# A change to a kernel

A Trainium2 kernel in raw Bass. Each change is traced through the code before it is run; then its result is given, and at the end why.

## The inputs

From the reference program:

~~~python
D_MODEL = 1024
BATCH = 1
SEQ = 1024
DEPTH = 1
D_MIX = D_MODEL
D_HGRN = D_MIX // 2
HGRN_HEAD_DIM = 128
HGRN_HEADS = D_HGRN // HGRN_HEAD_DIM
HGRN_CHUNK = 64
D_RG = D_MIX - D_HGRN
RG_BLOCKS = 8
RG_BLOCK_DIM = D_RG // RG_BLOCKS
CONV_WIDTH = 4
RG_C = 8.0
D_IN = 4 * D_HGRN + 2 * D_RG
N_GROUPS = 4
EXPERTS_PER_GROUP = 8
N_EXPERTS = N_GROUPS * EXPERTS_PER_GROUP
TOP_K = 2
D_EXPERT = D_MODEL // 2
MOE_BLOCK = 256
EPS = 1e-6
kernel_name = "hybrid_hgrn2_rglru_hmoe_block"
_drawn_inputs = setup_inputs
def setup_inputs(seed: int = 0) -> dict:
    key = jax.random.key(seed)
    ks = jax.random.split(key, 28)
    f32 = jnp.float32
    def nrm(k, shape, fan_in):
        return jax.random.normal(k, shape, f32) * (fan_in ** -0.5)
    def gain(k, n):
        return 1.0 + 0.05 * jax.random.normal(k, (DEPTH, n), f32)
    def small(k, shape):
        return 0.01 * jax.random.normal(k, shape, f32)
    u = jax.random.uniform(ks[17], (DEPTH, D_RG), f32, minval=0.9, maxval=0.999)
    s = u ** (1.0 / RG_C)
    rg_lambda = jnp.log(s) - jnp.log1p(-s)
    return {
        "x": jax.random.normal(ks[0], (BATCH, SEQ, D_MODEL), f32),
        "c": jax.random.normal(ks[1], (BATCH, D_MODEL), f32),
        "w_ada": 0.5 * nrm(ks[2], (DEPTH, D_MODEL, 6 * D_MODEL), D_MODEL),
        "b_ada": small(ks[3], (DEPTH, 6 * D_MODEL)),
        "g_pre_mix": gain(ks[4], D_MODEL),
        "g_post_mix": gain(ks[5], D_MODEL),
        "g_pre_ffn": gain(ks[6], D_MODEL),
        "g_post_ffn": gain(ks[7], D_MODEL),
        "w_in": nrm(ks[8], (DEPTH, D_MODEL, D_IN), D_MODEL),
        "hgrn_gamma": jax.random.normal(ks[9], (DEPTH + 1, D_HGRN), f32),
        "hgrn_norm_g": gain(ks[10], D_HGRN),
        "conv_w": nrm(ks[11], (DEPTH, CONV_WIDTH, D_RG), CONV_WIDTH),
        "conv_b": small(ks[12], (DEPTH, D_RG)),
        "rg_w_r": nrm(ks[13], (DEPTH, RG_BLOCKS, RG_BLOCK_DIM, RG_BLOCK_DIM), RG_BLOCK_DIM),
        "rg_b_r": small(ks[14], (DEPTH, D_RG)),
        "rg_w_i": nrm(ks[15], (DEPTH, RG_BLOCKS, RG_BLOCK_DIM, RG_BLOCK_DIM), RG_BLOCK_DIM),
        "rg_b_i": small(ks[16], (DEPTH, D_RG)),
        "rg_lambda": rg_lambda,
        "rg_norm_g": gain(ks[18], D_RG),
        "w_out": nrm(ks[19], (DEPTH, D_MIX, D_MODEL), D_MIX),
        "w_router_group": nrm(ks[20], (DEPTH, D_MODEL, N_GROUPS), D_MODEL),
        "b_router_group": small(ks[21], (DEPTH, N_GROUPS)),
        "w_router_expert": nrm(ks[22], (DEPTH, D_MODEL, N_EXPERTS), D_MODEL),
        "b_router_expert": small(ks[23], (DEPTH, N_EXPERTS)),
        "w1": nrm(ks[24], (DEPTH, N_EXPERTS, D_MODEL, D_EXPERT), D_MODEL),
        "w3": nrm(ks[25], (DEPTH, N_EXPERTS, D_MODEL, D_EXPERT), D_MODEL),
        "w2": nrm(ks[26], (DEPTH, N_EXPERTS, D_EXPERT, D_MODEL), D_EXPERT),
    }
def setup_inputs(seed=0):
    import zlib
    import numpy as np
    out = dict(_drawn_inputs(seed))
    spreads = {}
    factors = {'g_post_ffn': 4.133, 'rg_b_r': 8.0, 'rg_b_i': 8.0, 'b_router_group': 6.279}
    for name, (base, spread) in spreads.items():
        noise = np.random.default_rng([zlib.crc32(name.encode()), seed]).standard_normal(out[name].shape)
        drawn = base * np.exp(spread * noise) if base else spread * noise
        out[name] = __import__('jax').numpy.asarray(drawn.astype(out[name].dtype))
    for name, factor in factors.items():
        out[name] = (out[name] * factor).astype(out[name].dtype)
    return out
~~~

## The kernel

This version passes the check below. Parts that the changes do not touch are left out, as marked.

~~~python
import numpy as np
import concourse.bass as bass
from concourse import mybir
F32 = mybir.dt.float32
F32R = mybir.dt.float32r
I32 = mybir.dt.int32
ALU = mybir.AluOpType
ACT = mybir.ActivationFunctionType
AX = mybir.AxisListType
P = 128
D = 1024
T = 1024
KD = D // P
NT = T // P
HALF = 512
CH = 512
HEADS = 4
CT = CH // P
NG, EPG = 4, 8
NE = NG * EPG
FE = D // 2
KF = FE // P
NCHUNK = T // P
LEVELS = (2, 4, 8, 16, 32, 64)
N_OVER = (2 * T - NE) // P
N_BLOCKS = NE + N_OVER
EPS = 1e-6
UNUSED = 4096
PARAM = {}
# ... lines 30 to 34 left out
N_PARAM = _at
CONST = {}
# ... lines 37 to 41 left out
N_CONST = _at
MASK_BASE = P
# ... lines 44 to 46 left out
    def fill(name, ct, half):
        steps.append(("proj", name, ct, half))
# ... lines 49 to 61 left out
    def ada_step():
        u = next(ada, None)
        if pending:
            steps.append(("row", pending.pop(0)))
        if u is not None:
            steps.append(("ada", u))
            pending.append(u)
# ... lines 69 to 99 left out
STEPS = mixer_steps()
GROUPS = {s[1:]: n for n, s in enumerate([s for s in STEPS if s[0] == "proj"])}
LEVEL_ORDER = {s: n for n, s in enumerate([s for s in STEPS if s[0] in ("base", "level")])}
PIECES = ["xr", "yr", "q", "f", "iv", "gz"]
PIECE_COL = {"q": 0, "f": 512, "iv": 1024, "gz": 1536, "xr": 2048, "yr": 2560}
def build(nc, x, x_t, params, consts, masks, w_ada, mod_rows, w_in, w_r, w_i, w_out, w_route, w1, w3, w2, out):
    KB = 256
    ps = nc.alloc_psum_tensor("banks", [P, 8, HALF], F32)
    h2_rows = nc.dram_tensor("h2_rows", [T, D], F32).ap()
    y_rows = nc.dram_tensor("y_rows", [2 * T, D], F32).ap()
    mod_raw = nc.dram_tensor("mod_raw", [8, HALF], F32).ap()
    mod_done = nc.dram_tensor("mod_done", [8, HALF], F32).ap()
    arena = nc.alloc_sbuf_tensor("arena", [P, 207 * KB], F32)
    base = nc.sbuf_base - 207 * 1024
    def halves(name, kb, a, b):
        return nc.alloc_sbuf_tensor_at(name, [P, a, b], F32R, offset=base + int(kb * 1024))[:, :, :]
    drawn = {}
    def region(kb, cols, dtype=None):
        if (kb, cols) not in drawn:
            drawn[kb, cols] = nc.alloc_sbuf_tensor_at(f"buf_{len(drawn)}", [P, cols], F32, offset=base + int(kb * 1024))[:, :]
        a = drawn[kb, cols]
        return a if dtype is None else a.bitcast(dtype)
    def region3(kb, a, b):
        return region(kb, a * b).rearrange("p (a b) -> p a b", a=a)
    ring = [region3(kb, KD, HALF) for kb in (0, 16)]
    hT = region3(32, KD, T)
    fbuf = region3(64, HEADS, T)
    qbuf = region3(80, HEADS, T)
    kbuf = region3(96, HEADS, T)
    pbuf = region3(112, HEADS, T)
    vbuf = region3(128, NCHUNK, CH)
    gzbuf = region3(144, HEADS, T)
    rgbuf = region3(160, CT, T)
    t2buf = region3(176, HEADS, HALF)
    early = [region3(kb, KD, HALF) for kb in (64, 80, 128, 144)]
    sq = region3(96, 2, T)
    rbc = region(104, T)
    acc_early = region3(108, 2, HALF)
    gy = region3(128, CT, T)
    xc, rgate, igate, th = (region(112 + 4 * n, T) for n in range(4))
    k_nat, states = region3(32, 2, T), region3(40, 2, T)
    osq, orr = region3(48, 2, T), region3(56, 2, T)
    modbc = region(128, 4 * T).rearrange("p (a b) -> p a b", a=4)
    x1 = region(96, NT * T).rearrange("p (a b) -> p a b", a=NT)
    xtile = region3(176, 2, T)
    h2 = region3(32, 2, T)
    junk = region(88, T)
    h2T = region3(80, 2, T)
    x_ring = region3(176, 2, D)
    w_hi, w_lo = halves("w_hi", 144, 4, D), halves("w_lo", 160, 4, D)
    x_hi, x_lo = halves("x_hi", 128, 2, D), halves("x_lo", 136, 2, D)
# ... lines 151 to 155 left out
    smalls = region(184, 23 * KB)
    def small(cols, dtype=None):
        a = smalls[:, at[0]:at[0] + cols]
        at[0] += cols
        return a if dtype is None else a.bitcast(dtype)
    con = small(N_CONST)
    par = small(N_PARAM)
    msk_at = at[0]
    msk = small(MASK_BASE + 64 * len(LEVELS), I32)
    wrt = small(KD * 36).rearrange("p (a b) -> p a b", a=KD)
    bd_at = at[0]
    bd = small(2 * CT * P).rearrange("p (g c j) -> p g c j", g=2, c=CT)
    A1, SH1 = small(8), small(8)
    lb, omlb, cl = small(4), small(4), small(4)
    eps = small(1)
    cs = small(8)
    tiny = small(4 * 12).rearrange("p (a b) -> p a b", a=12)
    ptot = small(HEADS * 8).rearrange("p (a b) -> p a b", a=HEADS)
    ssq = small(3 * 8).rearrange("p (a b) -> p a b", a=3)
    rst = small(3 * 8).rearrange("p (a b) -> p a b", a=3)
    acc = small(2 * 256).rearrange("p (a b) -> p a b", a=2)
    ada_at = at[0]
    ada_half = small(KD * 256).rearrange("p (a b) -> p a b", a=KD)
    rowt = small(2 * 256).rearrange("p (a b) -> p a b", a=2)
    assert at[0] <= 23 * KB, at[0] / KB
    scratch = region(128, 4 * T)
# ... lines 182 to 185 left out
    def keep(cols, dtype=None):
        a = smalls[:, rat[0]:rat[0] + cols]
        rat[0] += cols
        assert rat[0] <= at[0]
        return a if dtype is None else a.bitcast(dtype)
# ... lines 191 to 203 left out
    def C(name, rows=P):
        o, n = CONST[name]
        return con[0:rows, o:o + n]
    def PR(name, i=None):
        o, n = PARAM[name]
        return par[:, o:o + n] if i is None else par[:, o + i:o + i + 1]
    ident, ones = C("ident"), C("ones")
    def sem(name):
        return nc.alloc_semaphore(name)
# ... lines 213 to 215 left out
    ld_early = [sem(f"ld_early{i}") for i in range(4)]
    ld_ring = [sem(f"ld_ring{i}") for i in range(2)]
    ld_ada = sem("ld_ada")
    ld_xt = [sem(f"ld_xtile{i}") for i in range(2)]
    ld_m = [sem(f"ld_expert{i}") for i in range(6)]
    ld_g = [sem(f"ld_gather{i}") for i in range(2)]
    (bd_zero, cs_ready, sq_ready, sq_summed, rms_ready, xs_ready, acc_ready, modc_ready, a1_ready, h_ready,
     proj_done, evac_done, conv_done, gate_mm, gates_ready, sqrt_in, sqrt_out, scan_done, gmul_done, rgsq_ready,
     rgsq_summed, rgrms_ready, ob_ready, row_mm, row_ready, row_sent, p_zero, prep_done, step_mm, merged, updated,
     kt_mm, kt_ready, ds_mm, st_ready, o_mm, osq_ready, os_mm, orr_ready, oa_ready, fix_ready, fix_sent,
     mix_mm, ss_ready, sd_ready, r1_ready, x1_ready, r2_ready, h2_ready, h2_sent, h2t_mm, h2t_ready, logit_mm,
     lg_ready, ex_ready, mm_ready, rank_mm, ab_ready, tab_mm, route_ready, dve_chain, act_chain, pool_chain,
     lbin_ready, lbexp_ready) = (sem(n) for n in
        ("bd_zero cs_ready sq_ready sq_summed rms_ready xs_ready acc_ready modc_ready a1_ready h_ready "
         "proj_done evac_done conv_done gate_mm gates_ready sqrt_in sqrt_out scan_done gmul_done rgsq_ready "
         "rgsq_summed rgrms_ready ob_ready row_mm row_ready row_sent p_zero prep_done step_mm merged updated "
         "kt_mm kt_ready ds_mm st_ready o_mm osq_ready os_mm orr_ready oa_ready fix_ready fix_sent "
         "mix_mm ss_ready sd_ready r1_ready x1_ready r2_ready h2_ready h2_sent h2t_mm h2t_ready logit_mm "
         "lg_ready ex_ready mm_ready rank_mm ab_ready tab_mm route_ready dve_chain act_chain pool_chain "
         "lbin_ready lbexp_ready").split())
    (xg_tr, xt_ready, sil_ready, g_ready, g_tr, ghi_ready, glo_ready, y_act, y_dve, hi_ready, lo_ready, w_used, xlo_ready, x_clear) = (sem(n) for n in
        "xg_tr xt_ready sil_ready g_ready g_tr ghi_ready glo_ready y_act y_dve hi_ready lo_ready w_used xlo_ready x_clear".split())
    y_sent = [sem(f"y_sent{i}") for i in range(2)]
    xidx_ready, sidx_ready = sem("xidx_ready"), sem("sidx_ready")
    (ld_ov, ov_x, ov_xtr, ov_hi, ov_lo, ov_used, ov_xhi, ov_xlo, ov_sil, ov_g, ov_gtr, ov_ghi, ov_glo,
     ov_ysb, ov_sent) = (sem(n) for n in
# ... lines 242 to 252 left out
    def chain_of(eng, s):
        count = [0]
        def link(ins):
            count[0] += 1
            ins.then_inc(s, 1)
            eng.wait_ge(s, count[0])
        return link
    passed = sem("passed")
    def stand(eng, s, value):
        eng.wait_ge(s, value)
        eng.sem_inc(passed, 1)
    def quarter(piece, r):
        return piece.rearrange("p a b -> p (a b)")[:, r * D:(r + 1) * D]
    def pairs(buf, m):
        return buf.rearrange("p (b two m) -> p b two m", two=2, m=m)
    def block_products(h, m):
        if m == 1:
            return fbuf[:, h, :]
        if m == 2:
            return t2buf[:, h, :]
        if m == P:
            return ptot[:, h, :]
        o = 512 - 1024 // m * 2
        return fbuf[:, h, o:o + T // m]
    def level_bank(s):
        n = LEVEL_ORDER[s]
        return 4 + 2 * (n % 2), max(n - 1, 0)
    block_cm = nc.Block()
    with block_cm as block:
# ... lines 282 to 370 left out
            def load_pair(i):
                if i >= 2:
                    sp.wait_ge(fin_b, i - 1)
                sp.dma_start(y_pair[:, i % 2, :, :], y_rows.rearrange("(j t) d -> t j d", j=2)[i * P:(i + 1) * P]).then_inc(ld_y[i % 2], 16)
# ... lines 375 to 383 left out
            for i in range(2):
                sp.wait_ge(o_sent[i], 16 * NT // 2)
        @block.gpsimd
        def _(pool):
            link = chain_of(pool, pool_chain)
            link(pool.memset(eps, EPS))
            pool.memset(bd.rearrange("p g c j -> p (g c j)"), 0.0).then_inc(bd_zero, 1)
            for u in range(16):
                if u:
                    pool.wait_ge(acc_ready, 4 + u)
                c = 4 * HALF + u * 256
                pool.dma_start(ada_half, ada_v[:, :, c:c + 256]).then_inc(ld_ada, 16)
                if u == 3:
                    pool.wait_ge(ob_ready, CT)
                    pool.memset(pbuf.rearrange("p a b -> p (a b)"), 0.0).then_inc(p_zero, 1)
            for i in range(NT):
                pool.wait_ge(h2_ready, i + 1)
                pool.dma_start(h2_rows[i * P:(i + 1) * P, :], h2[:, i % 2, :]).then_inc(h2_sent, 16)
                pool.wait_ge(h2_sent, 16 * (i + 1))
# ... lines 403 to 406 left out
            def gather(idx, dst, s):
                pool.indirect_dma_start(dst, None, h2_rows, bass.IndirectOffsetOnAxis(ap=idx, axis=0),
                                        bounds_check=T - 1, oob_is_err=False).then_inc(s, 16)
            def scatter(idx, s):
                pool.indirect_dma_start(y_rows, bass.IndirectOffsetOnAxis(ap=idx, axis=0), y_sb, None,
                                        bounds_check=2 * T - 1, oob_is_err=False).then_inc(s, 16)
            def gather_block(b, q, ring_used=True):
                if ring_used:
                    pool.wait_ge(xg_tr, b - 1)
                pool.tensor_copy(xidx[:, q:q + 1], ttab[:, bass.ds(b, 1)]).then_inc(xidx_ready, 1)
                stand(pool, xidx_ready, b + 1)
                gather(xidx[:, q:q + 1], x_ring[:, q, :], ld_g[q])
            def scatter_block(b, q):
                pool.wait_ge(y_act, b + 1)
                pool.wait_ge(y_dve, b + 1)
                pool.tensor_copy(sidx[:, q:q + 1], tbl[:, bass.ds(b, 1)]).then_inc(sidx_ready, 1)
                stand(pool, sidx_ready, b + 1)
                scatter(sidx[:, q:q + 1], y_sent[q])
# ... lines 425 to 447 left out
        def _(act):
            link = chain_of(act, act_chain)
            act.wait_ge(ld_par, 16)
            act.activation(cs, PR("c"), ACT.Silu).then_inc(cs_ready, 1)
            for k in range(KD):
                act.wait_ge(ld_x[k // 4], 16)
                if k >= 2:
                    act.wait_ge(sq_summed, k - 1)
                act.activation(sq[:, k % 2, :], hT[:, k, :], ACT.Square).then_inc(sq_ready, 1)
            act.wait_ge(lbin_ready, 1)
            act.activation(tiny[:, 0:3, :], tiny[:, 0:3, :], ACT.Exp).then_inc(lbexp_ready, 1)
            act.wait_ge(pool_chain, 1)
            act.wait_ge(sq_summed, KD)
            act.activation(rbc, ps[:, 0:2, :].rearrange("p a b -> p (a b)"), ACT.Sqrt, bias=eps, scale=1.0 / D).then_inc(rms_ready, 1)
            act.wait_ge(a1_ready, 1)
            for k in range(KD):
                act.wait_ge(xs_ready, k + 1)
                act.activation(hT[:, k, :], hT[:, k, :], ACT.Identity, bias=SH1[:, k:k + 1], scale=A1[:, k:k + 1]).then_inc(h_ready, 1)
            act.wait_ge(ld_bd, 64)
            n_row = 0
            for step in STEPS:
                kind = step[0]
                if kind == "proj":
                    _, name, a, half = step
# ... lines 472 to 492 left out
                elif kind == "gate":
                    ct = step[1]
                    act.wait_ge(gate_mm, ct + 1)
                    if ct:
                        act.wait_ge(scan_done, ct)
                    act.activation(rgate, ps[:, 4:6, :].rearrange("p a b -> p (a b)"), ACT.Sigmoid, bias=PR("br", ct)).then_inc(gates_ready, 1)
                    act.activation(igate, ps[:, 6:8, :].rearrange("p a b -> p (a b)"), ACT.Sigmoid, bias=PR("bi", ct)).then_inc(gates_ready, 1)
                    act.wait_ge(gates_ready, 4 * ct + 1)
                    act.activation(th, rgate, ACT.Tanh, scale=cl[:, ct:ct + 1]).then_inc(gates_ready, 1)
                    act.wait_ge(gates_ready, 4 * ct + 3)
                    act.activation(rgate, rgate, ACT.Exp, scale=cl[:, ct:ct + 1]).then_inc(gates_ready, 1)
                elif kind == "scan":
                    ct = step[1]
                    act.wait_ge(sqrt_in, ct + 1)
                    act.activation(xc, xc, ACT.Sqrt, scale=-1.0).then_inc(sqrt_out, 1)
                elif kind == "rg_norm":
                    act.wait_ge(scan_done, CT)
                    for ct in range(CT):
                        act.wait_ge(gmul_done, ct + 1)
                        if ct >= 2:
                            act.wait_ge(rgsq_summed, ct - 1)
                        act.activation((xc, rgate)[ct % 2], rgbuf[:, ct, :], ACT.Square).then_inc(rgsq_ready, 1)
                    act.wait_ge(rgsq_summed, CT)
                    act.activation(igate, ps[:, 4:6, :].rearrange("p a b -> p (a b)"), ACT.Sqrt, bias=eps, scale=1.0 / CH).then_inc(rgrms_ready, 1)
                elif kind == "row":
                    u = step[1]
                    act.wait_ge(row_mm, u + 1)
                    if u >= 2:
                        act.wait_ge(row_sent, 16 * (u - 1))
                    act.activation(rowt[0:1, u % 2, :], ps[0:1, 3, (u % 2) * 256:(u % 2) * 256 + 256], ACT.Copy).then_inc(row_ready, 1)
                    act.wait_ge(row_ready, u + 1)
                    if u:
                        act.wait_ge(row_sent, 16 * u)
                    act.dma_start(mod_raw[u // 2:u // 2 + 1, (u % 2) * 256:(u % 2) * 256 + 256], rowt[0:1, u % 2, :]).then_inc(row_sent, 16)
            def k_out(h):
                act.wait_ge(kt_mm, h + 1)
                if h >= 2:
                    act.wait_ge(ds_mm, h - 1)
                act.activation(k_nat[:, h % 2, :], ps[:, 0:2, :].rearrange("p a b -> p (a b)"), ACT.Copy).then_inc(kt_ready, 1)
            def o_out(h):
                act.wait_ge(o_mm, h + 1)
                if h >= 2:
                    act.wait_ge(os_mm, h - 1)
                act.activation(osq[:, h % 2, :], ps[:, 4:6, :].rearrange("p a b -> p (a b)"), ACT.Square).then_inc(osq_ready, 1)
                act.wait_ge(os_mm, h + 1)
                if h >= 2:
                    act.wait_ge(oa_ready, h - 1)
                act.activation(orr[:, h % 2, :], ps[:, 6:8, :].rearrange("p a b -> p (a b)"), ACT.Sqrt, bias=eps, scale=1.0 / P).then_inc(orr_ready, 1)
            k_out(0)
            for h in range(HEADS):
                if h + 1 < HEADS:
                    k_out(h + 1)
                o_out(h)
            def h2_out(i):
                act.wait_ge(h2t_mm, i + 1)
                if i >= 2:
                    act.wait_ge(logit_mm, i - 1)
                act.activation(h2T[:, i % 2, :], ps[:, 4:6, :].rearrange("p a b -> p (a b)"), ACT.Copy).then_inc(h2t_ready, 1)
            for i in range(NT):
                act.wait_ge(mix_mm, i + 1)
                link(act.activation(junk, ps[:, 2 * (i % 2):2 * (i % 2) + 2, :].rearrange("p a b -> p (a b)"), ACT.Square, accum_out=ssq[:, 0, i:i + 1]))
                act.activation(ssq[:, 0, i:i + 1], ssq[:, 0, i:i + 1], ACT.Sqrt, bias=eps, scale=1.0 / D).then_inc(ss_ready, 1)
                if i:
                    h2_out(i - 1)
                act.wait_ge(x1_ready, i + 1)
                link(act.activation(junk, x1[:, i, :], ACT.Square, accum_out=ssq[:, 1, i:i + 1]))
                act.activation(ssq[:, 1, i:i + 1], ssq[:, 1, i:i + 1], ACT.Sqrt, bias=eps, scale=1.0 / D).then_inc(sd_ready, 1)
            h2_out(NT - 1)
            act.wait_ge(lg_ready, 1)
            lg = scratch[:, 0:NT * 36]
            act.activation(lg, lg, ACT.Exp).then_inc(ex_ready, 1)
            def x_out(b, q):
                act.wait_ge(xg_tr, b + 1)
                act.activation(x_hi[:, q, :], ps[:, 6:8, :].rearrange("p a b -> p (a b)"), ACT.Copy).then_inc(xt_ready, 1)
            def w_high(n, piece, free=True):
                for r in range(4):
                    if free:
                        act.wait_ge(w_used, n + (r - 3))
                    act.activation(w_hi[:, r, :], quarter(piece, r), ACT.Copy).then_inc(hi_ready, 1)
            def silu_out(h1_done):
                act.wait_ge(w_used, h1_done)
                act.activation(sil, ps[:, 0, :], ACT.Silu).then_inc(sil_ready, 1)
            def g_out(b):
                act.wait_ge(g_tr, b + 1)
                act.activation(g_hi, ps[:, 2, :], ACT.Copy).then_inc(ghi_ready, 1)
            def y_out(y_done):
                act.wait_ge(w_used, y_done)
                act.activation(y_sb[:, 0:HALF], ps[:, 3, :], ACT.Copy).then_inc(y_act, 1)
            act.wait_ge(ld_m[0], 16)
            w_high(0, m_slots[0], free=False)
# ... lines 583 to 622 left out
            with act.Fori(0, N_OVER) as o:
                with act.If(o < n_over):
# ... lines 625 to 627 left out
                    for n in range(12):
                        if n >= 4:
                            act.wait_ge(ov_used, 12 * o + (n - 3))
                        if n == 8:
                            act.wait_ge(ov_used, 12 * o + 4)
                            act.activation(sil, ps[:, 0, :], ACT.Silu).then_inc(ov_sil, 1)
                        act.activation(w_hi[:, n % 4, :], quarter((m_slots[0], m_slots[1], m_slots2[2])[n // 4], n % 4), ACT.Copy).then_inc(ov_hi, 1)
                    act.wait_ge(ov_gtr, o + 1)
                    act.activation(g_hi, ps[:, 2, :], ACT.Copy).then_inc(ov_ghi, 1)
                    act.wait_ge(ov_used, 12 * o + 12)
                    act.activation(y_sb, ps[:, 3:5, :].rearrange("p a b -> p (a b)"), ACT.Copy).then_inc(ov_ysb, 1)
                    stand(act, ov_sent, 16 * (o + 1))
            for i in range(NT):
                act.wait_ge(ld_y[i % 2], 16 * (i // 2 + 1))
                if i >= 2:
                    act.wait_ge(fin_g, i - 1)
                act.activation(y_sum[:, i % 2, :], y_pair[:, i % 2, 0, :], ACT.Copy, scale=wtok[:, 0, i:i + 1]).then_inc(fin_a, 1)
                act.wait_ge(fin_b, i + 1)
                link(act.activation(junk, y_sum[:, i % 2, :], ACT.Square, accum_out=ssq[:, 2, i:i + 1]))
                act.activation(ssq[:, 2, i:i + 1], ssq[:, 2, i:i + 1], ACT.Sqrt, bias=eps, scale=1.0 / D).then_inc(fin_s, 1)
        @block.vector
        def _(dve):
# ... lines 650 to 655 left out
            link(dve.tensor_scalar(s0, PR("lam"), -1.0, None, ALU.mult))
            dve.tensor_tensor(ab, PR("lam"), s0, ALU.min).then_inc(lbin_ready, 1)
            dve.wait_ge(lbexp_ready, 1)
            link(dve.tensor_tensor(s0, e0, e1, ALU.add))
# ... lines 660 to 672 left out
            link(dve.scalar_tensor_tensor(cl, s2, -16.0, s1, ALU.mult, ALU.add))
            def ada_acc(dst, src, n):
                link(dve.tensor_scalar(dst, src[:, 0, :], cs[:, 0:1], None, ALU.mult))
                for k in range(1, KD):
                    ins = dve.scalar_tensor_tensor(dst, src[:, k, :], cs[:, k:k + 1], dst, ALU.mult, ALU.add)
                    if k < KD - 1:
                        link(ins)
                ins.then_inc(acc_ready, 1)
            dve.wait_ge(cs_ready, 1)
            for n in range(4):
                dve.wait_ge(ld_early[n], 16)
                if n >= 2:
                    dve.wait_ge(modc_ready, n - 1)
                ada_acc(acc_early[:, n % 2, :], early[n], n)
            dve.wait_ge(rms_ready, 1)
            link(dve.reciprocal(rbc, rbc))
            dve.wait_ge(modc_ready, 4)
            o = PARAM["b_ada"][0]
            dve.tensor_tensor(SH1, ps[:, 2, 0:8], par[:, o:o + 8], ALU.add)
            link(dve.tensor_tensor(A1, ps[:, 2, 8:16], par[:, o + 8:o + 16], ALU.add))
            dve.scalar_tensor_tensor(A1, A1, 1.0, PR("g_pre"), ALU.add, ALU.mult).then_inc(a1_ready, 1)
            for k in range(KD):
                dve.tensor_tensor(hT[:, k, :], hT[:, k, :], rbc, ALU.mult).then_inc(xs_ready, 1)
            for step in STEPS:
                kind = step[0]
                if kind == "conv":
                    ct = step[1]
                    dve.wait_ge(evac_done, GROUPS[("xr", ct, 1)] + 1)
                    if ct:
                        dve.wait_ge(scan_done, ct)
                    link(dve.tensor_scalar(xc, rgbuf[:, ct, :], PR("cw3", ct), PR("cb", ct), ALU.mult, ALU.add))
                    for j in range(1, 4):
# ... lines 705 to 708 left out
                elif kind == "gate":
# ... lines 710 to 713 left out
                    link(dve.tensor_tensor(xc, rgate, rgate, ALU.mult))
                    dve.scalar_tensor_tensor(xc, xc, 1.0, th, ALU.add, ALU.mult).then_inc(sqrt_in, 1)
                    dve.wait_ge(sqrt_out, ct + 1)
                    link(dve.tensor_tensor(igate, igate, xc, ALU.mult))
# ... lines 718 to 729 left out
                elif kind == "rg_norm":
                    dve.wait_ge(rgrms_ready, 1)
                    link(dve.reciprocal(igate, igate))
                    for ct in range(CT):
                        dve.scalar_tensor_tensor(rgbuf[:, ct, :], rgbuf[:, ct, :], PR("rgg", ct), igate, ALU.mult, ALU.mult).then_inc(ob_ready, 1)
                elif kind == "prep":
                    h = step[1]
# ... lines 737 to 745 left out
                elif kind == "base":
# ... lines 747 to 758 left out
                    dve.tensor_tensor(k2, k2, f2[:, :, 1:2].to_broadcast([P, T // 2, 2]), ALU.mult)
                    dve.tensor_tensor(t2buf[:, h, :].unsqueeze(2), f2[:, :, 0:1], f2[:, :, 1:2], ALU.mult).then_inc(updated, 1)
                elif kind == "level":
                    _, m, h = step
# ... lines 763 to 776 left out
                    dve.tensor_tensor(ke, ke, tm[:, :, 1:2].to_broadcast([P, nb, m]), ALU.mult)
                    dve.tensor_tensor(block_products(h, 2 * m).unsqueeze(2), tm[:, :, 0:1], tm[:, :, 1:2], ALU.mult).then_inc(updated, 1)
            def fix_rows():
                dve.wait_ge(ld_fix, 32)
                r, b_, a_, g_ = (modfix[0:8, n, :] for n in range(4))
                link(dve.tensor_tensor(r, r, b_, ALU.add))
                link(dve.tensor_tensor(r, r, a_, ALU.add))
                dve.tensor_tensor(r, r, g_, ALU.mult).then_inc(fix_ready, 1)
            fix_rows()
            def state_chain(h):
                dve.wait_ge(ds_mm, h + 1)
                if h >= 2:
                    dve.wait_ge(o_mm, h - 1)
                if h == 0:
                    dve.wait_ge(updated, len(LEVEL_ORDER))
                st = states[:, h % 2, :].rearrange("p (c v) -> p c v", v=P)
                ds = ps[:, 2:4, :].rearrange("p a b -> p (a b)").rearrange("p (c v) -> p c v", v=P)
                ins = dve.tensor_copy(st[:, 1, :], ds[:, 0, :])
                for c in range(1, NCHUNK - 1):
                    link(ins)
                    ins = dve.scalar_tensor_tensor(st[:, c + 1, :], st[:, c, :], ptot[:, h, c:c + 1], ds[:, c, :], ALU.mult, ALU.add)
                ins.then_inc(st_ready, 1)
            def head_norm(h):
                dve.wait_ge(orr_ready, h + 1)
                r = orr[:, h % 2, :]
                link(dve.reciprocal(r, r))
                link(dve.scalar_tensor_tensor(r, ps[:, 4:6, :].rearrange("p a b -> p (a b)"), PR("hg", h), r, ALU.mult, ALU.mult))
                dve.tensor_tensor(gzbuf[:, h, :], gzbuf[:, h, :], r, ALU.mult).then_inc(oa_ready, 1)
            state_chain(0)
            for h in range(HEADS):
                if h + 1 < HEADS:
                    state_chain(h + 1)
                head_norm(h)
            dve.wait_ge(ld_mod, 32)
            gate1, shift2, scale2 = modbc[:, 0, :], modbc[:, 1, :], modbc[:, 2, :]
            for i in range(NT):
                dve.wait_ge(ss_ready, i + 1)
                link(dve.reciprocal(rst[:, 0, i:i + 1], ssq[:, 0, i:i + 1]))
                mix = ps[:, 2 * (i % 2):2 * (i % 2) + 2, :].rearrange("p a b -> p (a b)")
                link(dve.scalar_tensor_tensor(x1[:, i, :], mix, rst[:, 0, i:i + 1], gate1, ALU.mult, ALU.mult))
                dve.wait_ge(ld_xt[i % 2], 16 * (i // 2 + 1))
                dve.tensor_tensor(x1[:, i, :], x1[:, i, :], xtile[:, i % 2, :], ALU.add).then_inc(x1_ready, 1)
# ... lines 819 to 826 left out
            def w_low(n, piece):
                for r in range(4):
                    dve.wait_ge(hi_ready, n + (r + 1))
                    dve.tensor_tensor(w_lo[:, r, :], quarter(piece, r), as32(w_hi[:, r, :]), ALU.subtract).then_inc(lo_ready, 1)
            rt = [0]
            def tmp(*shape):
                n = int(np.prod(shape))
                a = scratch[:, rt[0]:rt[0] + n]
                rt[0] += n
                assert rt[0] <= 3 * T
                if len(shape) == 2:
                    a = a.rearrange("p (a b) -> p a b", a=shape[0])
                elif len(shape) == 3:
                    a = a.rearrange("p (a b c) -> p a b c", a=shape[0], b=shape[1])
                return a
# ... lines 842 to 851 left out
            dve.tensor_tensor(lgg, lgg, gmax.to_broadcast([P, NT, NG]), ALU.subtract)
            dve.tensor_tensor(lge, lge, emax.to_broadcast([P, NT, NG, EPG]), ALU.subtract).then_inc(lg_ready, 1)
            dve.wait_ge(ex_ready, 1)
            def top(vals, n, rev):
                m, w, wm, oh = tmp(NT, 1), tmp(NT, n), tmp(NT, 1), tmp(NT, n)
                link(dve.tensor_reduce(m, vals, AX.X, ALU.max))
                link(dve.tensor_tensor(w, vals, m.to_broadcast([P, NT, n]), ALU.is_equal))
                link(dve.tensor_tensor(w, w, C(rev).unsqueeze(1).to_broadcast([P, NT, n]), ALU.mult))
                link(dve.tensor_reduce(wm, w, AX.X, ALU.max))
                link(dve.tensor_tensor(oh, w, wm.to_broadcast([P, NT, n]), ALU.is_equal))
                return m, oh
# ... lines 863 to 906 left out
            link(dve.tensor_tensor_scan(end, C("ones")[:, 0:NE], n_f, 0.0, ALU.mult, ALU.add))
# ... lines 908 to 947 left out
            def x_low(b, q):
                dve.wait_ge(xt_ready, b + 1)
                dve.tensor_tensor(x_lo[:, q, :], ps[:, 6:8, :].rearrange("p a b -> p (a b)"), as32(x_hi[:, q, :]), ALU.subtract).then_inc(xlo_ready, 1)
            def g_low(b):
                dve.wait_ge(ghi_ready, b + 1)
                dve.tensor_tensor(g_lo, ps[:, 2, :], as32(g_hi), ALU.subtract).then_inc(glo_ready, 1)
            def g_out(b, h3_done):
                dve.wait_ge(sil_ready, b + 1)
                dve.wait_ge(w_used, h3_done)
                dve.tensor_tensor(sil, sil, ps[:, 1, :], ALU.mult).then_inc(g_ready, 1)
            def y_half(y_done):
                dve.wait_ge(w_used, y_done)
                dve.tensor_copy(y_sb[:, HALF:D], ps[:, 4, :]).then_inc(y_dve, 1)
# ... lines 961 to 965 left out
            def block_step(b, n, q, sent, last=False):
                s3, s2, s1 = (3, 4, 5) if q == 1 else (0, 1, 2)
                w_low(n, m_slots[s3])
                g_low(b - 1)
                w_low(n + 4, m_slots2[s2])
                g_out(b, n + 4)
                if not last:
                    x_low(b + 1, 1 - q)
                w_low(n + 8, m_slots[s1] if not last else m_slots2[s1])
                if b is not first:
                    dve.wait_ge(y_sent[q], sent)
                y_half(n + 8)
# ... lines 978 to 1017 left out
        @block.tensor
        def _(pe):
            mm = nc.tensor.matmul
            pe.wait_ge(ld_con, 16)
            for k in range(KD):
                pe.wait_ge(sq_ready, k + 1)
                for half in range(2):
                    ins = mm(ps[:, half, :], ones, sq[:, k % 2, half * HALF:(half + 1) * HALF], start=k == 0, stop=k == KD - 1)
                ins.then_inc(sq_summed, 1)
            for n in range(4):
                pe.wait_ge(acc_ready, n + 1)
                for j in range(4):
                    ins = mm(ps[:, 2, 4 * n + j:4 * n + j + 1], acc_early[:, n % 2, j * P:(j + 1) * P], ones[:, 0:1], start=True, stop=True)
                ins.then_inc(modc_ready, 1)
            seen = set()
            for step in STEPS:
                kind = step[0]
                if kind == "proj":
                    _, name, a, half = step
                    g = GROUPS[step[1:]]
                    if g < 3:
                        pe.wait_ge(rms_ready, 1)
# ... lines 1040 to 1066 left out
                elif kind == "rg_norm":
                    pe.wait_ge(gates_ready, 4 * CT)
                    for ct in range(CT):
                        pe.wait_ge(rgsq_ready, ct + 1)
                        for half in range(2):
                            ins = mm(ps[:, 4 + half, :], ones, (xc, rgate)[ct % 2][:, half * HALF:(half + 1) * HALF], start=ct == 0, stop=ct == CT - 1)
                        ins.then_inc(rgsq_summed, 1)
                elif kind == "row":
                    u = step[1]
                    pe.wait_ge(acc_ready, 4 + u + 1)
                    if u:
                        pe.wait_ge(row_ready, u)
                    mm(ps[0:1, 3, (u % 2) * 256:(u % 2) * 256 + 256], ones[:, 0:1], acc[:, u % 2, :], start=True, stop=True).then_inc(row_mm, 1)
                elif kind in ("base", "level"):
                    n = LEVEL_ORDER[step]
                    bank, free = level_bank(step)
                    h = step[-1]
                    if n == 0:
                        pe.wait_ge(rgrms_ready, 1)
# ... lines 1086 to 1094 left out
                    ins.then_inc(step_mm, 1)
            def k_transposes(h):
                if h == 0:
                    pe.wait_ge(updated, len(LEVEL_ORDER))
                    pe.wait_ge(evac_done, len(GROUPS))
                    pe.wait_ge(row_ready, 16)
                    pe.wait_ge(merged, len(LEVEL_ORDER))
                else:
                    pe.wait_ge(kt_ready, h)
                o_ = ps[:, 0:2, :].rearrange("p a b -> p (a b)")
                for c in range(NCHUNK):
                    ins = nc.tensor.transpose(o_[:, c * P:(c + 1) * P], kbuf[:, h, c * P:(c + 1) * P], ident)
                ins.then_inc(kt_mm, 1)
            def state_sums(h):
                pe.wait_ge(kt_ready, h + 1)
                if h:
                    pe.wait_ge(st_ready, h)
                o_ = ps[:, 2:4, :].rearrange("p a b -> p (a b)")
                for c in range(NCHUNK - 1):
                    ins = mm(o_[:, c * P:(c + 1) * P], k_nat[:, h % 2, c * P:(c + 1) * P], vbuf[:, c, h * P:(h + 1) * P], start=True, stop=True)
                ins.then_inc(ds_mm, 1)
            def outputs(h):
                pe.wait_ge(st_ready, h + 1)
                if h:
                    pe.wait_ge(oa_ready, h)
                o_ = ps[:, 4:6, :].rearrange("p a b -> p (a b)")
                for c in range(NCHUNK):
                    dst = o_[:, c * P:(c + 1) * P]
                    ins = mm(dst, vbuf[:, c, h * P:(h + 1) * P], pbuf[:, h, c * P:(c + 1) * P], start=True, stop=c == 0)
                    if c:
                        ins = mm(dst, states[:, h % 2, c * P:(c + 1) * P], qbuf[:, h, c * P:(c + 1) * P], start=False, stop=True)
                ins.then_inc(o_mm, 1)
            def output_sums(h):
                pe.wait_ge(osq_ready, h + 1)
                for half in range(2):
                    ins = mm(ps[:, 6 + half, :], ones, osq[:, h % 2, half * HALF:(half + 1) * HALF], start=True, stop=True)
                ins.then_inc(os_mm, 1)
            k_transposes(0)
            state_sums(0)
            for h in range(HEADS):
                if h + 1 < HEADS:
                    k_transposes(h + 1)
                    state_sums(h + 1)
                outputs(h)
                output_sums(h)
            def mix(i):
                if i >= 2:
                    pe.wait_ge(x1_ready, i - 1)
                for half in range(2):
                    for k in range(KD):
                        if i == 0 and k >= 4:
                            pe.wait_ge(oa_ready, k - 3)
                        src = rgbuf[:, k, :] if k < 4 else gzbuf[:, k - 4, :]
                        ins = mm(ps[:, 2 * (i % 2) + half, :], src[:, i * P:(i + 1) * P], ring[half][:, (k + 4) % 8, :],
                                 start=k == 0, stop=k == KD - 1)
                ins.then_inc(mix_mm, 1)
            def logits(i):
# ... lines 1152 to 1154 left out
                else:
                    pe.wait_ge(oa_ready, HEADS)
                o_ = ps[:, 4:6, :].rearrange("p a b -> p (a b)")
                for k in range(KD):
# ... lines 1159 to 1177 left out
            mm(ps[:, 0, 0:NT * NE], ones, flat(m_pre[:, 0:NT, :]), start=False, stop=True)
            mm(ps[:, 1, 0:NE], ones, m_pre[:, NT, :], start=True, stop=True).then_inc(rank_mm, 1)
            for n in range(16):
                pe.wait_ge(ab_ready, n + 1)
                mm(ps[:, 2, 0:N_BLOCKS], a_oh[:, n % 2, :], b_oh[:, n % 2, :], start=n == 0, stop=n == 15).then_inc(tab_mm, 1)
            def x_transposes(b, q, loaded, wait_prev=True):
                pe.wait_ge(ld_g[q], loaded)
                if wait_prev:
                    pe.wait_ge(xlo_ready, b)
                o_ = ps[:, 6:8, :].rearrange("p a b -> p (a b)")
                for k in range(KD):
                    ins = nc.tensor.transpose(o_[:, k * P:(k + 1) * P], x_ring[:, q, k * P:(k + 1) * P], ident)
                ins.then_inc(xg_tr, 1)
            def products(out_, xh, xl, wh, wl, first_, last_):
                mm(out_, xh, wh, start=first_, stop=False)
                mm(out_, xh, wl, start=False, stop=False)
                return mm(out_, xl, wh, start=False, stop=last_)
            def hidden(bank, q, n, lo_s, used_s):
                for r in range(4):
                    pe.wait_ge(lo_s, n + (r + 1))
                    for kk in range(2):
                        k = 2 * r + kk
                        xs, ws = slice(k * P, (k + 1) * P), slice(kk * HALF, (kk + 1) * HALF)
                        ins = products(ps[:, bank, :], x_hi[:, q, xs], x_lo[:, q, xs], w_hi[:, r, ws], w_lo[:, r, ws], k == 0, k == KD - 1)
                    ins.then_inc(used_s, 1)
            def g_transposes(b):
                pe.wait_ge(g_ready, b + 1)
                for k in range(KF):
                    ins = nc.tensor.transpose(ps[:, 2, k * P:(k + 1) * P], sil[:, k * P:(k + 1) * P], ident)
                ins.then_inc(g_tr, 1)
            def down(n, lo_s, used_s):
                for r in range(KF):
                    pe.wait_ge(lo_s, n + (r + 1))
                    gs = slice(r * P, (r + 1) * P)
                    for half in range(2):
                        ws = slice(half * HALF, (half + 1) * HALF)
                        ins = products(ps[:, 3 + half, :], g_hi[:, gs], g_lo[:, gs], w_hi[:, r, ws], w_lo[:, r, ws], r == 0, r == KF - 1)
                    ins.then_inc(used_s, 1)
# ... lines 1216 to 1267 left out
def kernel(**inputs):
# ... lines 1269 to 1309 left out
    args = [nc.dram_tensor(k, v.shape, mybir.dt.from_np(v.dtype), kind="ExternalInput").ap() for k, v in arrays.items()]
    out = nc.dram_tensor("out_0", (T, D), F32, kind="ExternalOutput").ap()
# ... lines 1312 to 1315 left out
~~~

## The check

Each version is built for the chip and then run in the instruction-level simulator with its race detector on. The run must end, and the outputs must be finite and agree with the reference within bounds. A version can fail by a data race, a semaphore race, a deadlock, NaN or inf, wrong values, a read of memory that it has not written, or a refusal by the build. The simulator fills memory that was never written with NaN and refuses most reads of bytes that still belong to an earlier tile. The race detector takes semaphore waits and drains, with what follows from them, as order. Queue order serves between TensorE's matmuls and transposes, except in the row-tile case below; on another engine it does not order a compute instruction's write after an earlier compute instruction's read, whatever the distance. It also counts as data races, when nothing orders them, two engines on one PSUM bank and 32-partition quadrant, reads included; two matmuls from different row tiles of one tiling mode into one bank and quadrant; and two Pool instructions in which different Q7 cores both read or both write the same 16 partitions, the cores being counted from each operand's start partition. A wait on an engine's compute instruction covers its earlier compute instructions. Most reads of SBUF or PSUM bytes last written under another tensor's name are refused, padding included.

## Change 1, to the kernel above

~~~diff
--- before.py
+++ after.py
@@ -137,8 +137,9 @@
     acc_early = region3(108, 2, HALF)
     gy = region3(128, CT, T)
     xc, rgate, igate, th = (region(112 + 4 * n, T) for n in range(4))
+    early_row = th
     k_nat, states = region3(32, 2, T), region3(40, 2, T)
-    osq, orr = region3(48, 2, T), region3(56, 2, T)
+    osq, diag = region3(48, 2, T), region3(56, 2, T)
     modbc = region(128, 4 * T).rearrange("p (a b) -> p a b", a=4)
     x1 = region(96, NT * T).rearrange("p (a b) -> p a b", a=NT)
     xtile = region3(176, 2, T)
@@ -169,6 +170,7 @@
     lb, omlb, cl = small(4), small(4), small(4)
     eps = small(1)
     cs = small(8)
+    hrt = small(HEADS * 8).rearrange("p (a b) -> p a b", a=HEADS)
     tiny = small(4 * 12).rearrange("p (a b) -> p a b", a=12)
     ptot = small(HEADS * 8).rearrange("p (a b) -> p a b", a=HEADS)
     ssq = small(3 * 8).rearrange("p (a b) -> p a b", a=3)
@@ -222,14 +224,14 @@
     (bd_zero, cs_ready, sq_ready, sq_summed, rms_ready, xs_ready, acc_ready, modc_ready, a1_ready, h_ready,
      proj_done, evac_done, conv_done, gate_mm, gates_ready, sqrt_in, sqrt_out, scan_done, gmul_done, rgsq_ready,
      rgsq_summed, rgrms_ready, ob_ready, row_mm, row_ready, row_sent, p_zero, prep_done, step_mm, merged, updated,
-     kt_mm, kt_ready, ds_mm, st_ready, o_mm, osq_ready, os_mm, orr_ready, oa_ready, fix_ready, fix_sent,
+     kt_mm, kt_ready, ds_mm, st_ready, o_mm, osq_ready, os_mm, hsd_ready, osb_ready, gzo_ready, diag_ready, bc_mm, erow_mm, erow_ready, oa_ready, fix_ready, fix_sent,
      mix_mm, ss_ready, sd_ready, r1_ready, x1_ready, r2_ready, h2_ready, h2_sent, h2t_mm, h2t_ready, logit_mm,
      lg_ready, ex_ready, mm_ready, rank_mm, ab_ready, tab_mm, route_ready, dve_chain, act_chain, pool_chain,
      lbin_ready, lbexp_ready) = (sem(n) for n in
         ("bd_zero cs_ready sq_ready sq_summed rms_ready xs_ready acc_ready modc_ready a1_ready h_ready "
          "proj_done evac_done conv_done gate_mm gates_ready sqrt_in sqrt_out scan_done gmul_done rgsq_ready "
          "rgsq_summed rgrms_ready ob_ready row_mm row_ready row_sent p_zero prep_done step_mm merged updated "
-         "kt_mm kt_ready ds_mm st_ready o_mm osq_ready os_mm orr_ready oa_ready fix_ready fix_sent "
+         "kt_mm kt_ready ds_mm st_ready o_mm osq_ready os_mm hsd_ready osb_ready gzo_ready diag_ready bc_mm erow_mm erow_ready oa_ready fix_ready fix_sent "
          "mix_mm ss_ready sd_ready r1_ready x1_ready r2_ready h2_ready h2_sent h2t_mm h2t_ready logit_mm "
          "lg_ready ex_ready mm_ready rank_mm ab_ready tab_mm route_ready dve_chain act_chain pool_chain "
          "lbin_ready lbexp_ready").split())
@@ -390,7 +392,7 @@
             pool.memset(bd.rearrange("p g c j -> p (g c j)"), 0.0).then_inc(bd_zero, 1)
             for u in range(16):
                 if u:
-                    pool.wait_ge(acc_ready, 4 + u)
+                    pool.wait_ge(acc_ready, 2 + u)
                 c = 4 * HALF + u * 256
                 pool.dma_start(ada_half, ada_v[:, :, c:c + 256]).then_inc(ld_ada, 16)
                 if u == 3:
@@ -459,6 +461,9 @@
             act.wait_ge(pool_chain, 1)
             act.wait_ge(sq_summed, KD)
             act.activation(rbc, ps[:, 0:2, :].rearrange("p a b -> p (a b)"), ACT.Sqrt, bias=eps, scale=1.0 / D).then_inc(rms_ready, 1)
+            for n in range(2):
+                act.wait_ge(erow_mm, n + 1)
+                act.activation(early_row[0:1, n * HALF:(n + 1) * HALF], ps[0:1, 3 + n, :], ACT.Copy).then_inc(erow_ready, 1)
             act.wait_ge(a1_ready, 1)
             for k in range(KD):
                 act.wait_ge(xs_ready, k + 1)
@@ -530,19 +535,22 @@
                     act.wait_ge(ds_mm, h - 1)
                 act.activation(k_nat[:, h % 2, :], ps[:, 0:2, :].rearrange("p a b -> p (a b)"), ACT.Copy).then_inc(kt_ready, 1)
             def o_out(h):
+                o_ = ps[:, 4:6, :].rearrange("p a b -> p (a b)")
                 act.wait_ge(o_mm, h + 1)
                 if h >= 2:
                     act.wait_ge(os_mm, h - 1)
-                act.activation(osq[:, h % 2, :], ps[:, 4:6, :].rearrange("p a b -> p (a b)"), ACT.Square).then_inc(osq_ready, 1)
+                act.activation(osq[:, h % 2, :], o_, ACT.Square).then_inc(osq_ready, 1)
+                act.activation(kbuf[:, h, :], o_, ACT.Copy, scale=PR("hg", h)).then_inc(osb_ready, 1)
+            def head_root(h):
                 act.wait_ge(os_mm, h + 1)
-                if h >= 2:
-                    act.wait_ge(oa_ready, h - 1)
-                act.activation(orr[:, h % 2, :], ps[:, 6:8, :].rearrange("p a b -> p (a b)"), ACT.Sqrt, bias=eps, scale=1.0 / P).then_inc(orr_ready, 1)
+                act.activation(hrt[:, h, :], ps[:, 6, 0:NCHUNK], ACT.Sqrt, bias=eps, scale=1.0 / P).then_inc(hsd_ready, 1)
             k_out(0)
+            k_out(1)
             for h in range(HEADS):
-                if h + 1 < HEADS:
-                    k_out(h + 1)
                 o_out(h)
+                if h + 2 < HEADS:
+                    k_out(h + 2)
+                head_root(h)
             def h2_out(i):
                 act.wait_ge(h2t_mm, i + 1)
                 if i >= 2:
@@ -679,20 +687,18 @@
                         link(ins)
                 ins.then_inc(acc_ready, 1)
             dve.wait_ge(cs_ready, 1)
-            for n in range(4):
+            for n in range(2):
                 dve.wait_ge(ld_early[n], 16)
-                if n >= 2:
-                    dve.wait_ge(modc_ready, n - 1)
-                ada_acc(acc_early[:, n % 2, :], early[n], n)
+                ada_acc(acc_early[:, n, :], early[n], n)
             dve.wait_ge(rms_ready, 1)
             link(dve.reciprocal(rbc, rbc))
+            for k in range(KD):
+                dve.tensor_tensor(hT[:, k, :], hT[:, k, :], rbc, ALU.mult).then_inc(xs_ready, 1)
             dve.wait_ge(modc_ready, 4)
             o = PARAM["b_ada"][0]
             dve.tensor_tensor(SH1, ps[:, 2, 0:8], par[:, o:o + 8], ALU.add)
             link(dve.tensor_tensor(A1, ps[:, 2, 8:16], par[:, o + 8:o + 16], ALU.add))
             dve.scalar_tensor_tensor(A1, A1, 1.0, PR("g_pre"), ALU.add, ALU.mult).then_inc(a1_ready, 1)
-            for k in range(KD):
-                dve.tensor_tensor(hT[:, k, :], hT[:, k, :], rbc, ALU.mult).then_inc(xs_ready, 1)
             for step in STEPS:
                 kind = step[0]
                 if kind == "conv":
@@ -796,17 +802,28 @@
                     link(ins)
                     ins = dve.scalar_tensor_tensor(st[:, c + 1, :], st[:, c, :], ptot[:, h, c:c + 1], ds[:, c, :], ALU.mult, ALU.add)
                 ins.then_inc(st_ready, 1)
+            def head_gate(h):
+                dve.wait_ge(osb_ready, h + 1)
+                dve.tensor_tensor(gzbuf[:, h, :], gzbuf[:, h, :], kbuf[:, h, :], ALU.mult).then_inc(gzo_ready, 1)
+            def head_diag(h):
+                dve.wait_ge(hsd_ready, h + 1)
+                link(dve.reciprocal(hrt[:, h, :], hrt[:, h, :]))
+                dve.tensor_tensor(diag[:, h % 2, :].rearrange("p (c t) -> p c t", c=NCHUNK), ident.unsqueeze(1).to_broadcast([P, NCHUNK, P]),
+                                  hrt[:, h, :].unsqueeze(2).to_broadcast([P, NCHUNK, P]), ALU.mult).then_inc(diag_ready, 1)
             def head_norm(h):
-                dve.wait_ge(orr_ready, h + 1)
-                r = orr[:, h % 2, :]
-                link(dve.reciprocal(r, r))
-                link(dve.scalar_tensor_tensor(r, ps[:, 4:6, :].rearrange("p a b -> p (a b)"), PR("hg", h), r, ALU.mult, ALU.mult))
-                dve.tensor_tensor(gzbuf[:, h, :], gzbuf[:, h, :], r, ALU.mult).then_inc(oa_ready, 1)
+                dve.wait_ge(bc_mm, h + 1)
+                dve.wait_ge(gzo_ready, h + 1)
+                dve.tensor_tensor(gzbuf[:, h, :], gzbuf[:, h, :], ps[:, 6:8, :].rearrange("p a b -> p (a b)"), ALU.mult).then_inc(oa_ready, 1)
             state_chain(0)
+            state_chain(1)
             for h in range(HEADS):
-                if h + 1 < HEADS:
-                    state_chain(h + 1)
-                head_norm(h)
+                head_gate(h)
+                if h:
+                    head_norm(h - 1)
+                if h + 2 < HEADS:
+                    state_chain(h + 2)
+                head_diag(h)
+            head_norm(HEADS - 1)
             dve.wait_ge(ld_mod, 32)
             gate1, shift2, scale2 = modbc[:, 0, :], modbc[:, 1, :], modbc[:, 2, :]
             for i in range(NT):
@@ -1024,10 +1041,22 @@
                 for half in range(2):
                     ins = mm(ps[:, half, :], ones, sq[:, k % 2, half * HALF:(half + 1) * HALF], start=k == 0, stop=k == KD - 1)
                 ins.then_inc(sq_summed, 1)
-            for n in range(4):
+            for n in range(2):
                 pe.wait_ge(acc_ready, n + 1)
                 for j in range(4):
-                    ins = mm(ps[:, 2, 4 * n + j:4 * n + j + 1], acc_early[:, n % 2, j * P:(j + 1) * P], ones[:, 0:1], start=True, stop=True)
+                    ins = mm(ps[:, 2, 4 * n + j:4 * n + j + 1], acc_early[:, n, j * P:(j + 1) * P], ones[:, 0:1], start=True, stop=True)
+                ins.then_inc(modc_ready, 1)
+            pe.wait_ge(cs_ready, 1)
+            for n in range(2):
+                pe.wait_ge(ld_early[2 + n], 16)
+                for k in range(KD):
+                    ins = mm(ps[0:1, 3 + n, :], cs[:, k:k + 1], early[2 + n][:, k, :], start=k == 0, stop=k == KD - 1)
+                ins.then_inc(erow_mm, 1)
+            for n in range(2):
+                pe.wait_ge(erow_ready, n + 1)
+                for j in range(4):
+                    o = (4 * n + j) * P
+                    ins = mm(ps[:, 2, 8 + 4 * n + j:9 + 4 * n + j], early_row[0:1, o:o + P], ones[0:1, 0:1], start=True, stop=True)
                 ins.then_inc(modc_ready, 1)
             seen = set()
             for step in STEPS:
@@ -1073,7 +1102,7 @@
                         ins.then_inc(rgsq_summed, 1)
                 elif kind == "row":
                     u = step[1]
-                    pe.wait_ge(acc_ready, 4 + u + 1)
+                    pe.wait_ge(acc_ready, 2 + u + 1)
                     if u:
                         pe.wait_ge(row_ready, u)
                     mm(ps[0:1, 3, (u % 2) * 256:(u % 2) * 256 + 256], ones[:, 0:1], acc[:, u % 2, :], start=True, stop=True).then_inc(row_mm, 1)
@@ -1116,7 +1145,7 @@
             def outputs(h):
                 pe.wait_ge(st_ready, h + 1)
                 if h:
-                    pe.wait_ge(oa_ready, h)
+                    pe.wait_ge(osb_ready, h)
                 o_ = ps[:, 4:6, :].rearrange("p a b -> p (a b)")
                 for c in range(NCHUNK):
                     dst = o_[:, c * P:(c + 1) * P]
@@ -1125,18 +1154,32 @@
                         ins = mm(dst, states[:, h % 2, c * P:(c + 1) * P], qbuf[:, h, c * P:(c + 1) * P], start=False, stop=True)
                 ins.then_inc(o_mm, 1)
             def output_sums(h):
+                if h:
+                    pe.wait_ge(oa_ready, h)
                 pe.wait_ge(osq_ready, h + 1)
+                for c in range(NCHUNK):
+                    ins = mm(ps[:, 6, c:c + 1], osq[:, h % 2, c * P:(c + 1) * P], ones[:, 0:1], start=True, stop=True)
+                ins.then_inc(os_mm, 1)
+            def root_rows(h):
+                pe.wait_ge(diag_ready, h + 1)
+                if h:
+                    pe.wait_ge(oa_ready, h)
                 for half in range(2):
-                    ins = mm(ps[:, 6 + half, :], ones, osq[:, h % 2, half * HALF:(half + 1) * HALF], start=True, stop=True)
-                ins.then_inc(os_mm, 1)
-            k_transposes(0)
-            state_sums(0)
+                    ins = mm(ps[:, 6 + half, :], ones, diag[:, h % 2, half * HALF:(half + 1) * HALF], start=True, stop=True)
+                ins.then_inc(bc_mm, 1)
+            for h in range(2):
+                k_transposes(h)
+                state_sums(h)
             for h in range(HEADS):
-                if h + 1 < HEADS:
-                    k_transposes(h + 1)
-                    state_sums(h + 1)
                 outputs(h)
+                if h:
+                    root_rows(h - 1)
+                if h + 2 < HEADS:
+                    k_transposes(h + 2)
                 output_sums(h)
+                if h + 2 < HEADS:
+                    state_sums(h + 2)
+            root_rows(HEADS - 1)
             def mix(i):
                 if i >= 2:
                     pe.wait_ge(x1_ready, i - 1)
~~~

### Trace

1. Hunks in order.
- Aliases: `early_row = th` (kb 124-128); `orr` becomes `diag` (kb 56-64).
- Smalls: `hrt`, 32 columns.
- Semaphores: `orr_ready` goes; hsd, osb, gzo, diag, bc, erow_mm and erow_ready come.
- Pool: `acc_ready` wait 4+u becomes 2+u.
- ACT: two copies from banks 3 and 4 into `early_row`; `o_out` split, with kbuf written; `head_root`; new loop order.
- DVE: two `ada_acc` instead of four; the hT scaling moves before A1; head_gate, head_diag and head_norm.
- PE: row products into banks 3/4 and K=1 products into bank 2; the row wait becomes 2+u+1; outputs waits on osb; sums into bank 6 columns 0-7; `root_rows` into banks 6-7; new order.

2. Counts on `acc_ready`. DVE now gives 2 early increments, then one per ada unit. Pool before unit u needs unit u-1 done: 2+u, so u=1 gives 3 and u=15 gives 17. PE at u=0 needs 3, at u=15 needs 18. Both match. `modc_ready` still reaches 4, two from each PE loop. The ada step itself lies in omitted lines.

3. Is early_row free and written under its name? acc_early ends at 112, early[2] starts at 128, and th is 124-128, so nothing early lies there. ACT writes `early_row[0:1, n * HALF:(n + 1) * HALF]` for n=0,1 and PE reads o=0..384 after erow_ready 1, then 512..896 after 2. Same tensor name as th. The later Tanh write follows `act.wait_ge(gate_mm, ct + 1)`, a later PE instruction, which covers the PE reads.

4. Are the new early operands legal and ready? cs[:,k:k+1] is [128,1], early[2+n][:,k,:] is [128,512]; output [1,512] fills one bank. PE waits `cs_ready` and `ld_early[2 + n]`. Start is at k=0 only, so the sum over 8 k is right. The second product has K=1: [1,128] against ones [1,1] gives [128,1] in columns 8-11, then 12-15, exactly what A1 reads. Each start=True clears bits over bank 2 but leaves data, as the Trainium skill says in its PSUM page, and none of these columns accumulates.

5. Could K=1 matmuls, in a different tiling mode, collide with the K=128 ones in bank 2? PE waits erow_ready before them; ACT gives that after erow_mm, which covers the earlier bank 2 matmuls. A later projection into bank 2 needs hT from ACT, behind `a1_ready`, behind modc_ready 4; the exact proj wait is omitted, but its input hT is made only after that point. Ordered.

6. Early banks 3 and 4: ACT reads bank 3 while PE may write bank 4, which are distinct. The later row in bank 3 and gate or level in bank 4 follow PE's wait for erow_ready 2. No overlap.

7. Does moving hT scaling block anything? DVE scales after rms_ready and its linked reciprocal; ACT waits erow_mm, a1_ready, then xs_ready. PE reaches erow from acc_ready 2, before DVE's modc wait. No cycle. The rms_ready wait also covers ACT's Square reads of hT.

8. Who now reads early[2], early[3]? PE only. Later writers of kb 128-160 evacuate projections, which come after these reads in PE order; their exact waits are in omitted lines, and the evacuated data exists only after a later PE instruction.

9. Head loop run for deadlock.
- PE: k0, s0, k1, s1, out0, k2, sums0, s2, out1, root0, k3, sums1, s3, out2, root1, sums2, out3, root2, sums3, root3.
- ACT: k_out 0, 1, o_out0, k_out2, root0, o_out1, k_out3, root1, o_out2, root2, o_out3, root3.
- DVE: chain0, chain1, gate0, chain2, diag0, gate1, norm0, chain3, diag1, gate2, norm1, diag2, gate3, norm2, diag3, norm3.

sums0 needs osq 1, from o_out0, free. s2 needs kt_ready 3: k_out2 needs kt_mm 3, issued before sums0. chain2 needs ds_mm 3 from s2. root0 needs diag0, after chain2: met. sums1 needs oa 1 = norm0, after gate1 (osb 2, from out1) and bc_mm 1 (root0): met. s3 needs kt_ready 4 from k_out3, before ACT's root1. chain3 needs ds_mm 4 and then diag1 needs os_mm 2 through hsd: both issued before out2. At the end sums3 needs oa 3 = norm2 after gate3, which needs o_out3 from out3: met; root3, norm3 follow. No cycle.

10. Bank 6 reuse. sums(h) waits oa_ready h, so norm(h-1) has left 6-7. head_root reads columns 0-7 after os_mm; root_rows(h) waits diag_ready h+1, which follows hsd_ready. sums(h+1) comes after root_rows(h) and oa h+1. At h=0 the levels are done by `merged` at k_transposes(0). Clean.

11. Banks 4-5: DVE no longer reads them. outputs(h) waits osb_ready h; osb comes after osq on ACT and covers it. Logits later wait oa_ready HEADS, which follows osb 4 through head_gate. Banks 0-3 close by kt_ready and st_ready as needed before mix.

12. SBUF rotation: k_nat slot 0 at h=2 waits ds_mm 1; states slot 0 waits o_mm 1; osq slot 0 waits os_mm 1. diag slot 0 at h=2 follows norm1's bc_mm 2, covering root0. hrt has a slice per head.

13. kbuf rewritten by ACT: is head h already transposed? k_transposes(h) precedes outputs(h) in PE order in all four cases, and o_mm h+1 covers it. Level updates precede through PE's `updated` wait. gate reads kbuf after osb. x1 later overwrites kb 96-112 from the same DVE queue, a write after read that queue order does not settle; `dve.wait_ge(gzo_ready, h + 1)`, up to 4, settles it.

14. Values. o is [v, t]. osq chunk as lhsT against ones gives sums with t on partitions, one column per chunk. Root and reciprocal per t; diag[t', c, t] = ident × hrt; ones.T × diag gives the inverse root of t on every partition. kbuf holds o × hg; gz × that × inverse is the old expression. mix waits oa_ready k-3, as before. ACT Copy with a per-partition scale is an operand form ScalarE takes; head_norm has one PSUM input.

15. Space: smalls grow by 128 bytes; N_CONST and N_PARAM are omitted, so the total cannot be formed. Loads reusing kb 56-64 are omitted too; diag's last reader is finished by oa_ready 4, when orr's was.

16. Forecast: no fault found in the printed lines. The riskiest new access is ACT writing kbuf, with x1 later over it; o_mm h+1 and gzo_ready close it. What remains is the smalls assert and omitted loads. A pass is expected.

Verdict before the run: it passes the check (chance of passing: 88 in 100).

### Result

The version passed the check.

## Why change 1 passed

A near version failed with a data race:

~~~text
PsumBankConflict: PSUM bank conflict (core 0): PE WRITE(banks) and the earlier DVE READ(banks) both use PSUM bank 3, partitions 0-31, and nothing orders them: the earlier instruction is DVE instruction #385 and engine PE is only synchronized with DVE instructions through #378.
[cut]
~~~

From that version to this one:

~~~diff
--- before.py
+++ after.py
@@ -544,5 +544,5 @@
             def head_root(h):
                 act.wait_ge(os_mm, h + 1)
-                act.activation(hrt[:, h, :], ps[:, 3, 384 + 8 * h:392 + 8 * h], ACT.Sqrt, bias=eps, scale=1.0 / P).then_inc(hsd_ready, 1)
+                act.activation(hrt[:, h, :], ps[:, 6, 0:NCHUNK], ACT.Sqrt, bias=eps, scale=1.0 / P).then_inc(hsd_ready, 1)
             k_out(0)
             k_out(1)
@@ -1155,7 +1155,9 @@
                 ins.then_inc(o_mm, 1)
             def output_sums(h):
+                if h:
+                    pe.wait_ge(oa_ready, h)
                 pe.wait_ge(osq_ready, h + 1)
                 for c in range(NCHUNK):
-                    ins = mm(ps[:, 3, 384 + 8 * h + c:385 + 8 * h + c], osq[:, h % 2, c * P:(c + 1) * P], ones[:, 0:1], start=True, stop=True)
+                    ins = mm(ps[:, 6, c:c + 1], osq[:, h % 2, c * P:(c + 1) * P], ones[:, 0:1], start=True, stop=True)
                 ins.then_inc(os_mm, 1)
             def root_rows(h):
~~~

The place that could most easily have broken is the small per-head sum in `output_sums`. `k_transposes`/`state_sums` for head 1 run ahead of it, as they did before the change, so DVE may still be in `state_chain(1)`, reading banks 2-3 through `ds`, when PE reaches `output_sums(0)`. By then PE has waited on `st_ready` only up to 1, in `state_sums(1)` and `outputs(0)`.

The near version put the sums in bank 3, columns 384 and up. `ds[:, c, :]` stops at chunk 6, so those columns are unused, but the bank is shared. Each chain has 7 DVE instructions; the message's #378 and #385 differ by 7, so the pair is likely the end of chain 0 and the last read of chain 1.

The passing version writes `ps[:, 6, c:c + 1]`, a bank that `state_chain` never reads. Bank 6 is read by `head_norm`, hence the new `pe.wait_ge(oa_ready, h)`. `head_root` reads it before `diag_ready`, which `root_rows` awaits. Dropping only that new wait is not run.

The rule is the PSUM page's: two engines on one bank and quadrant must be ordered, even at disjoint columns; the message applies it. The kernel before the change also kept these sums out of bank 3, in banks 6 and 7.

The trace in hindsight. Step 10 decided it: "sums(h) waits oa_ready h, so norm(h-1) has left 6-7", with `diag_ready` guarding the read by `head_root`. No step is found false. Step 9's interleaving recounts correctly for all four heads. Step 16 ranked the kbuf rewrite as riskiest; the near failure was at the bank of the sums, which steps 10 and 11 had covered. Steps 2, 5, 8 and 15 rested partly on left-out lines: the ada step, the proj waits, the evacuations, and the smalls total and loads. The pass settles those doubts for the build and simulator only, not for a chip.

To carry over. When a small PSUM result moves into spare columns while another head's work runs ahead of it, list every engine still reading that bank, whatever the columns, and find the wait that orders each.
